# A change to a kernel

A Trainium2 kernel in Tile for eight cores. Each change is traced through the code before it is run; then its result is given, and at the end why.

## The inputs

From the reference program:

~~~python
D_MODEL = 1024
BATCH = 1
SEQ = 256
DEPTH = 2
HEAD_DIM = 64
MOBA_HEADS = D_MODEL // (2 * HEAD_DIM)
NSA_HEADS = D_MODEL // (2 * HEAD_DIM)
NSA_KV_GROUPS = 2
NSA_HPG = NSA_HEADS // NSA_KV_GROUPS
MOBA_BLOCK = 256
MOBA_TOPK = 3
CMP_LEN = 32
CMP_STRIDE = 16
SLC_BLOCK = 64
SLC_TOPN = 16
WINDOW = 512
Q_CHUNK = 128
RMS_EPS = 1e-6
NEG = -1e9
FORCE_BONUS = 1e4
MOBA_W = MOBA_HEADS * HEAD_DIM
NSA_W = NSA_HEADS * HEAD_DIM
KV_W = NSA_KV_GROUPS * HEAD_DIM
SPLITS = [MOBA_W] * 4 + [NSA_W] + [KV_W] * 6 + [3 * NSA_HEADS] + [NSA_W]
D_IN = sum(SPLITS)
kernel_name = "hybrid_moba_nsa_sandwich_adaln"
_drawn_inputs = setup_float32
def setup_float32(seed: int = 0) -> dict:
    key = jax.random.key(0)
    ks = jax.random.split(key, 16)
    L, D, dh = DEPTH, D_MODEL, HEAD_DIM
    nrm = lambda k, shape, s: jax.random.normal(k, shape, jnp.float32) * s
    return {
        "x": nrm(ks[0], (BATCH, SEQ, D), 1.0),
        "c": nrm(ks[1], (BATCH, D), 1.0),
        "w_ada": nrm(ks[2], (L, D, 3 * D), D ** -0.5),
        "b_ada": nrm(ks[3], (L, 3 * D), 0.01),
        "g_pre": 1.0 + nrm(ks[4], (L, D), 0.1),
        "g_post": 1.0 + nrm(ks[5], (L, D), 0.1),
        "w_in": nrm(ks[6], (L, D, D_IN), D ** -0.5),
        "w_out": nrm(ks[7], (L, D, D), D ** -0.5),
        "pe_k": nrm(ks[8], (L, CMP_LEN, dh), 0.1),
        "pe_v": nrm(ks[9], (L, CMP_LEN, dh), 0.1),
        "w_ck1": nrm(ks[10], (L, CMP_LEN * dh, dh), (CMP_LEN * dh) ** -0.5),
        "w_ck2": nrm(ks[11], (L, dh, dh), dh ** -0.5),
        "w_cv1": nrm(ks[12], (L, CMP_LEN * dh, dh), (CMP_LEN * dh) ** -0.5),
        "w_cv2": nrm(ks[13], (L, dh, dh), dh ** -0.5),
    }
def setup_float32(seed=0):
    import zlib
    import numpy as np
    out = dict(_drawn_inputs(seed))
    spreads = {}
    factors = {'b_ada': 3.149, 'pe_k': 8.0}
    for name, (base, spread) in spreads.items():
        noise = np.random.default_rng([zlib.crc32(name.encode()), seed]).standard_normal(out[name].shape)
        drawn = base * np.exp(spread * noise) if base else spread * noise
        out[name] = __import__('jax').numpy.asarray(drawn.astype(out[name].dtype))
    for name, factor in factors.items():
        out[name] = (out[name] * factor).astype(out[name].dtype)
    return out
def setup_inputs():
    return {k: jnp.asarray(v).astype(jnp.bfloat16) for k, v in setup_float32(0).items()}
~~~

## The kernel

This version passes the check below.

~~~python
import numpy as np
import ml_dtypes
from concourse import mybir, bass
BF = mybir.dt.bfloat16
F32 = mybir.dt.float32
ACT = mybir.ActivationFunctionType
OP = mybir.AluOpType
AX = mybir.AxisListType
NEG = -float(2 ** 30)
EPS = 1e-6
C_B = 0
C_BC = 384
C_SEL = 416
C_GM = 544
C_X = 546
TBW = 610
def input_shard_spec():
    return {
        "w_ada": (None, None, ("core_a", "core_b", "hbm")),
        "b_ada": (None, ("core_a", "core_b", "hbm")),
    }
def _tables():
    ta = np.zeros((128, 256), np.float32)
    p = np.arange(128)
    ta[p, p] = 1.0
    ta[:, 128:256] = (p[:, None] % 32 == p[None, :] % 32)
    tb = np.zeros((8, 128, TBW), np.float32)
    pos = np.arange(256)
    for c in range(8):
        sl = 2.0 ** (-(c + 1))
        t = tb[c]
        q0, q1 = pos[:128], pos[128:]
        def bias(q, k):
            return np.where(q[:, None] >= k[None, :], sl * k[None, :], NEG)
        t[:, 0:128] = bias(q0, q0)
        t[:, 128:384] = bias(q1, pos)
        kp = 16 * np.arange(15) + 31
        cb = np.full((256, 16), NEG)
        cb[:, :15] = np.where(pos[:, None] >= kp[None, :], sl * kp[None, :], NEG)
        cb[:31, 15] = 0.0
        t[:, C_BC:C_BC + 16] = cb[:128]
        t[:, C_BC + 16:C_BC + 32] = cb[128:]
        g = c // 4
        for d in range(64):
            t[d, C_SEL + 64 * g + d] = 1.0
        t[:, C_GM + g] = 0.125
        for u in range(32):
            tok = 32 * c + u
            t[tok % 128, C_X + 32 * (tok // 128) + u] = 1.0
    return ta.astype(ml_dtypes.bfloat16), tb.astype(ml_dtypes.bfloat16)
def kernel(tc, ins, outs):
    nc = tc.nc
    ta_np, tb_np = _tables()
    ta_d = nc.inline_tensor(ta_np, name="tab_a")
    tb_d = nc.inline_tensor(tb_np, name="tab_b")
    pid = nc.sync.partition_id()
    pid_g = nc.gpsimd.partition_id()
    V, S, P, G = nc.vector, nc.scalar, nc.tensor, nc.gpsimd
    SYNC = mybir.DependencyInfo(mybir.DependencyClass.Sync, mybir.DependencyReason.DATA)
    def nm_of(i):
        return (getattr(i, "ins", None) or i).name
    def gate(dma, after):
        tc.add_manual_dep(getattr(dma, "ins", None) or dma, nm_of(after), SYNC, reason="pace the loads")
    with tc.sbuf_pool(name="sbuf", bufs=1) as sb, tc.psum_pool(name="ps", bufs=1) as pp, tc.manual_schedule():
        def T(shape, dt, name):
            return sb.tile(shape, dt, name=name)
        def PS(name):
            return pp.tile([128, 512], F32, name="bank" + name)
        def PSB(name):
            return pp.tile([128, 512], F32, name="bank" + name)[:].bitcast(BF)
        ct = T([128, 8], BF, "ct")
        tabA = T([128, 256], BF, "tabA")
        tabB = T([128, TBW], BF, "tabB")
        wada = [T([128, 8, 384], BF, f"wada{l}") for l in range(2)]
        xr = T([128, 2, 1024], BF, "xr")
        rows = T([38, 128], BF, "rows")
        rowp = T([4, 2, 128], BF, "rowp")
        WKV = [T([128, 8, 99], BF, f"wkv{l}") for l in range(2)]
        WQ = [T([128, 8, 128], BF, f"wq{l}") for l in range(2)]
        WV = [T([128, 8, 128], BF, f"wv{l}") for l in range(2)]
        WZ = [T([128, 8, 128], BF, f"wz{l}") for l in range(2)]
        WC1 = [T([32, 2, 2, 4, 64], BF, f"wc1{l}") for l in range(2)]
        WC2 = [T([128, 64], BF, f"wc2{l}") for l in range(2)]
        WO = [T([128, 8, 1024], BF, f"wo{l}") for l in range(2)]
        gates = {}
        ones = T([128, 512], BF, "ones")
        V.memset(ones[:], 1.0)
        dum = T([128, 1], F32, "dum")
        S.activation(dum[:], ones[:, 0:1], ACT.Exp)
        A = nc.scalar.dma_start
        A(out=tabA[:], in_=ta_d[:, :])
        D = nc.sync.dma_start
        D(out=ct[:], in_=ins["c"][0].rearrange("(p k) -> p k", p=128))
        for a in range(2):
            D(out=xr[:, a, :], in_=ins["x"][0, 128 * a:128 * a + 128, :])
        wa = [ins["w_ada"][l].rearrange("(p k) c -> p k c", p=128) for l in range(2)]
        def ld_ada(l, h):
            return D(out=wada[l][:, 4 * h:4 * h + 4, :], in_=wa[l][:, 4 * h:4 * h + 4, :])
        ld_ada(0, 0)
        ld_ada(0, 1)
        def ld_small():
            for v, nm in enumerate(("pe_k", "pe_v")):
                src = ins[nm].rearrange("l (a i) d -> i (l a) d", a=2)[bass.ds(pid * 2, 2)]
                D(out=rowp[:, :, 64 * v:64 * v + 64], in_=src.rearrange("j q d -> q j d"))
        def seg(l, dst, base, width, k0=0, k1=8):
            wi = ins["w_in"][l].rearrange("(k p) c -> p k c", p=128)
            return D(out=dst[:, k0:k1, :], in_=wi[:, k0:k1, bass.ds(pid * width + base, width)])
        def ld_kv(l):
            seg(l, WKV[l][:, :, 64:96], 2560, 32)
            seg(l, WKV[l][:, :, 0:64], 2816, 64)
            seg(l, WKV[l][:, :, 96:99], 3328, 3)
        def ld_qk(l):
            return seg(l, WQ[l][:, :, 0:64], 0, 64), seg(l, WQ[l][:, :, 64:128], 512, 64)
        def ld_vq(l):
            return seg(l, WV[l][:, :, 0:64], 1024, 64), seg(l, WV[l][:, :, 64:128], 2048, 64)
        def ld_z(l):
            return seg(l, WZ[l][:, :, 0:64], 1536, 64), seg(l, WZ[l][:, :, 64:128], 3352, 64)
        def ld_c1(l, q=D, pd=pid):
            for v, nm in enumerate(("w_ck1", "w_cv1")):
                src = ins[nm][l].rearrange("(a r) e -> r a e", a=2)[bass.ds(pd * 128, 128)].rearrange("(x d) a e -> d a x e", d=32)
                for a in range(2):
                    q(out=WC1[l][:, v, a, :, :], in_=src[:, a])
        def ld_c2(l):
            D(out=WC2[l][0:64, :], in_=ins["w_ck2"][l])
            D(out=WC2[l][64:128, :], in_=ins["w_cv2"][l])
        def ld_o(l, q):
            i, hh = q // 2, q % 2
            src = ins["w_out"][l, 512 * hh + 256 * i:512 * hh + 256 * i + 256, :].rearrange("(k p) c -> p k c", p=64)
            return D(out=WO[l][64 * hh:64 * hh + 64, 4 * i:4 * i + 4, :], in_=src)
        def ld_tab():
            return D(out=tabB[:], in_=tb_d[bass.ds(pid, 1), :, :].rearrange("a p f -> p (a f)"))
        mhalf = T([128, 2], F32, "mhalf")
        G.memset(mhalf[:], -0.5)
        epsr = T([128, 4], F32, "epsr")
        G.memset(epsr[:], 0.0)
        G.memset(epsr[:, 0:1], EPS)
        G.memset(epsr[:, 3:4], EPS)
        Vm = [T([128, 2, 64], BF, f"vm{l}") for l in range(2)]
        Vn = [T([128, 4, 64], BF, f"vn{l}") for l in range(2)]
        Vc = [T([16, 64], BF, f"vc{l}") for l in range(2)]
        kcm = [T([64, 16], BF, f"kcm{l}") for l in range(2)]
        for l in range(2):
            G.memset(Vc[l][:], 0.0)
            G.memset(kcm[l][:], 0.0)
        ld_c1(0, nc.gpsimd.dma_start, pid_g)
        idb = tabA[:, 0:128]
        btf = T([128, 128], F32, "btf")
        gm = T([64, 2], F32, "gm")
        mod_l = [T([128, 3], F32, f"modl{l}") for l in range(2)]
        mod_e = [T([128, 8, 3], F32, f"mode{l}") for l in range(2)]
        kc_l = [T([32, 8, 32], BF, f"kcl{l}") for l in range(2)]
        kc_e = [T([32, 8, 32], BF, f"kce{l}") for l in range(2)]
        kv_l = [T([64, 256], BF, f"kvl{l}") for l in range(2)]
        kv_e = [T([64, 8, 256], BF, f"kve{l}") for l in range(2)]
        hid_l = [T([128, 8, 15], BF, f"hidl{l}") for l in range(2)]
        hid_e = [T([128, 8, 15], BF, f"hide{l}") for l in range(2)]
        yT_l = [T([128, 8, 32], BF, f"ytl{l}") for l in range(2)]
        yT_e = [T([128, 8, 32], BF, f"yte{l}") for l in range(2)]
        hT0 = T([128, 8, 256], BF, "hT0")
        h_l = [T([128, 4, 32], BF, f"hl{i}") for i in range(2)]
        h_e = [T([128, 8, 4, 32], BF, f"he{i}") for i in range(2)]
        xo_l = T([128, 256], BF, "xol")
        xo_e = T([128, 8, 256], BF, "xoe")
        def warm(n, bank="F"):
            if n:
                w = PS(bank)
                for _ in range(n):
                    P.matmul(w[:, 0:512], ones[:, 0:128], ones[:], start=True, stop=True)
        shared = [t[:] for t in (*mod_e, *kc_e, *kv_e, *hid_e, *yT_e, *h_e, xo_e)]
        nsem = len(shared) + 3
        with tc.collective(replica_groups=[list(range(8))], shared_outs=shared, sems=nsem) as cc:
            sems = list(cc.sems)
            def ag(dst, src, pat="R p f -> S p R f"):
                sem = sems.pop(0)
                n = cc.remote_dma_broadcast_einops(dst, src, remote_sem=sem, repeat=pat)
                cc.wait_inc(sem, n, acquire=[dst])
            def a2a(dst, src, pat="R p S f -> S p R f"):
                sem = sems.pop(0)
                n = cc.remote_dma_broadcast_einops(dst, src, remote_sem=sem, rearrange=pat)
                cc.wait_inc(sem, n, acquire=[dst])
            ld_kv(0)
            ld_small()
            warm(9, "H")
            cs = T([128, 8], BF, "cs")
            cth = T([128, 8], F32, "cth")
            S.activation(cth[:], ct[:], ACT.Tanh, scale=0.5)
            A(out=rows[32:38, :], in_=ins["b_ada"].rearrange("l (k p) -> (l k) p", p=128))
            A(out=rows[0:16, :], in_=ins["g_pre"].rearrange("l (k p) -> (l k) p", p=128))
            A(out=rows[16:32, :], in_=ins["g_post"].rearrange("l (k p) -> (l k) p", p=128))
            V.scalar_tensor_tensor(cth[:], cth[:], 1.0, ct[:], OP.add, OP.mult)
            V.tensor_scalar(cs[:], cth[:], 0.5, None, OP.mult)
            rT = T([128, 38], F32, "rT")
            rTb = T([32, 32], BF, "rTb")
            a_t = [T([128, 8], F32, f"a{l}") for l in range(2)]
            s_t = [None, None]
            gg = [T([128, 256], F32, f"gg{l}") for l in range(2)]
            gc = [T([128, 8], F32, f"gc{l}") for l in range(2)]
            gb = [T([128, 2, 4, 32], BF, f"gb{l}") for l in range(2)]
            mod_ps = {}
            def mod_mm(l, bank, h):
                if h == 0:
                    mod_ps[l] = PS(bank)
                for m in range(3):
                    for k in range(4 * h, 4 * h + 4):
                        gates[f"mm{l}{h}{m}"] = P.matmul(mod_ps[l][:, m:m + 1], wada[l][:, k, 128 * m:128 * m + 128], cs[:, k:k + 1], start=(k == 0 and m == 0), stop=(k == 7), skip_group_check=True)
            def mod_add(l):
                V.tensor_tensor(mod_l[l][:], mod_ps[l][:, 0:3], rT[:, 32 + 3 * l:35 + 3 * l], OP.add)
            def mod_as(l):
                e = mod_e[l][:].rearrange("p r m -> p (r m)")
                V.scalar_tensor_tensor(a_t[l][:], e[:, 8:16], 1.0, rT[:, 8 * l:8 * l + 8], OP.add, OP.mult)
                s_t[l] = e[:, 0:8]
            def mod_gb(l):
                e = mod_e[l][:].rearrange("p r m -> p (r m)")
                G.tensor_tensor(gc[l][:], e[:, 16:24], rT[:, 16 + 8 * l:24 + 8 * l], OP.mult)
                G.tensor_copy(gb[l][:], gc[l][:].rearrange("p (j h) -> p h j", h=2).unsqueeze(3).to_broadcast([128, 2, 4, 32]))
            def mod_gg(l, bank):
                ps = PS(bank)
                for hh in range(2):
                    P.matmul(ps[:, 128 * hh:128 * hh + 128], gb[l][:, hh, :, :].rearrange("p j t -> p (j t)"), idb, start=True, stop=True)
                return lambda: S.copy(gg[l][:], ps[:, 0:256])
            junk = T([128, 1024], BF, "junk")
            junk1 = T([128, 1024], BF, "junk1")
            junk2 = T([128, 256], F32, "junk2")
            ss0 = T([128, 2], F32, "ss0")
            r0v = T([128, 2], F32, "r0v")
            r0 = T([128, 2], F32, "r0")
            xn = T([128, 2, 1024], BF, "xn")
            xT = T([128, 8, 256], BF, "xT")
            V.scalar_tensor_tensor(junk1[:], xr[:, 0, :], 1.0, xr[:, 0, :], OP.mult, OP.mult, accum_out=ss0[:, 0:1])
            S.activation(junk[:], xr[:, 1, :], ACT.Square, accum_out=ss0[:, 1:2])
            for tt in range(2):
                V.tensor_scalar(r0v[:, tt:tt + 1], ss0[:, tt:tt + 1], 1.0 / 1024, EPS, OP.mult, OP.add)
                G.tensor_tensor(r0[:, tt:tt + 1], r0v[:, tt:tt + 1], mhalf[:, 0:1], OP.pow)
            G.tensor_scalar(btf[:], tabA[:, 128:256], 1.0 / 1024, None, OP.mult)
            for tt in range(2):
                V.tensor_scalar(xn[:, tt, :], xr[:, tt, :], r0[:, tt:tt + 1], None, OP.mult)
            warm(3, "H")
            tb = [PSB("F"), PSB("E"), PSB("G")]
            def x_T(tt):
                for k in range(8):
                    b, o = (tt, k) if tt == 0 else (1 + k // 4, k % 4)
                    P.transpose(tb[b][:, 128 * o:128 * o + 128], xn[:, tt, 128 * k:128 * k + 128], idb)
            mod_mm(0, "A", 0)
            x_T(0)
            ps_r = PSB("B")
            P.transpose(ps_r[:, 0:38], rows[:], idb[0:38, 0:38])
            mod_mm(0, "A", 1)
            x_T(1)
            V.tensor_copy(rT[:], ps_r[:, 0:38])
            S.copy(xT[:, :, 0:128], tb[0][:].rearrange("p (k t) -> p k t", k=8))
            mod_add(0)
            ag(mod_e[0][:], mod_l[0][:])
            gate(ld_qk(0)[0], gates["mm011"])
            seg(0, WV[0][:, :, 64:128], 2048, 64)
            seg(0, WV[0][:, :, 0:64], 1024, 64)
            ld_tab()
            ld_c2(0)
            V.tensor_copy(xT[:, 0:4, 128:256], tb[1][:, 0:512].rearrange("p (k t) -> p k t", k=4))
            S.copy(xT[:, 4:8, 128:256], tb[2][:, 0:512].rearrange("p (k t) -> p k t", k=4))
            warm(6, "H")
            mod_as(0)
            for k in range(8):
                if k in (1, 5):
                    S.activation(hT0[:, k, :], xT[:, k, :], ACT.Identity, bias=s_t[0][:, k:k + 1], scale=a_t[0][:, k:k + 1])
                elif k in (3, 7):
                    G.tensor_scalar(hT0[:, k, :], xT[:, k, :], a_t[0][:, k:k + 1], s_t[0][:, k:k + 1], OP.mult, OP.add)
                else:
                    V.tensor_scalar(hT0[:, k, :], xT[:, k, :], a_t[0][:, k:k + 1], s_t[0][:, k:k + 1], OP.mult, OP.add)
            xcur = T([128, 256], F32, "xcur0")
            h4_ = [T([128, 4, 15], F32, f"h4{l}") for l in range(2)]
            junk3 = T([128, 256], F32, "junk3")
            hb = [T([128, 1], F32, f"hb{l}") for l in range(2)]
            def mk_pe(bank):
                ps = PS(bank)
                for vh in range(4):
                    for j in range(2):
                        P.matmul(ps[0:32, 8 * vh + 4 * j:8 * vh + 4 * j + 4], rowp[:, j, 32 * vh:32 * vh + 32], idb[0:4, 0:4], start=True, stop=True)
                V.tensor_copy(rTb[:], ps[0:32, 0:32])
            def mk_hb(l, bank):
                ps = PS(bank)
                for v in range(2):
                    for x in range(8):
                        o = 16 * v + 8 * (x % 2) + 4 * ((x // 2) % 2) + 2 * l + x // 4
                        P.matmul(ps[64 * v:64 * v + 64, 0:1], WC1[l][:, v, x // 4, x % 4, :], rTb[:, o:o + 1], start=(x == 0), stop=(x == 7))
                V.tensor_copy(hb[l][:], ps[:, 0:1])
            for l in range(2):
                KO = list(range(8)) if l == 0 else [0, 2, 4, 6, 1, 3, 5, 7]
                hT = [(hT0[:, k, :] if l == 0 else h_e[k % 2][:, :, k // 2, :]) for k in range(8)]
                def proj(ps, W, lo, hi, p0=0, k0=0, k1=8):
                    for ki in range(k0, k1):
                        k = KO[ki]
                        mm = P.matmul(ps[p0:p0 + hi - lo, 0:256], W[:, k, lo:hi], hT[k], start=(ki == 0), stop=(ki == 7))
                    return mm
                ps_kv, ps_kc = PS("A"), PS("D")
                for k in KO:
                    P.matmul(ps_kv[0:64, 0:256], WKV[l][:, k, 0:64], hT[k], start=(k == KO[0]), stop=(k == KO[7]))
                    P.matmul(ps_kc[64:99, 0:256], WKV[l][:, k, 64:99], hT[k], start=(k == KO[0]), stop=(k == KO[7]))
                gates[f"kc{l}"] = V.tensor_copy(kc_l[l][:].rearrange("p s (i j) -> p s i j", j=2), ps_kc[64:96, 0:256].rearrange("p (i s j) -> p s i j", s=8, j=2))
                gates[f"kv{l}"] = S.copy(kv_l[l][:], ps_kv[0:64, 0:256])
                a2a(kc_e[l][:], kc_l[l][:])
                ag(kv_e[l][:], kv_l[l][:])
                if l == 0:
                    mod_gb(0)
                kv = kv_e[l]
                gate(ld_z(l)[0], gates[f"kc{l}"])
                ps_q, ps_k = PS("B"), PS("C")
                for k in KO:
                    P.matmul(ps_q[0:64, 0:256], WQ[l][:, k, 0:64], hT[k], start=(k == KO[0]), stop=(k == KO[7]))
                    P.matmul(ps_k[64:128, 0:256], WQ[l][:, k, 64:128], hT[k], start=(k == KO[0]), stop=(k == KO[7]))
                Qm = T([64, 256], BF, f"qm{l}")
                Km = T([64, 256], BF, f"km{l}")
                Qg = T([64, 2, 256], BF, f"qg{l}")
                vmT = T([64, 256], BF, f"vmt{l}")
                gT = T([3, 256], BF, f"gT{l}")
                S.copy(gT[:], ps_kc[96:99, 0:256])
                V.tensor_scalar(Qm[:], ps_q[0:64, 0:256], 0.125, None, OP.mult)
                S.copy(Km[:], ps_k[64:128, 0:256])
                if l == 0:
                    mk_pe("F")
                ps_v = PS("E")
                proj(ps_v, WV[l], 0, 128)
                if l == 0:
                    mk_hb(0, "F")
                if l == 0:
                    S.copy(gm[:], tabB[0:64, C_GM:C_GM + 2])
                def new_mx(nm):
                    return T([128, 2], F32, f"mx{nm}{l}"), T([128, 2], F32, f"sm{nm}{l}"), T([128, 2], F32, f"rc{nm}{l}")
                def st_bias(b):
                    s = PS(b)
                    P.matmul(s[:, 0:384], idb, tabB[:, C_B:C_B + 384], start=True, stop=False, skip_group_check=True)
                    return s
                def st_S(s, qk):
                    for i, (q, k) in enumerate(qk):
                        last = i == len(qk) - 1
                        P.matmul(s[:, 0:128], q[:, 0:128], k[:, 0:128], start=False, stop=last, skip_group_check=True)
                        P.matmul(s[:, 128:384], q[:, 128:256], k[:, 0:256], start=False, stop=last, skip_group_check=True)
                def st_max(s, mx, tt):
                    V.reduce_max(mx[0][:, tt:tt + 1], s[:, 128 * tt:128 + 256 * tt], AX.X, negate=True)
                def st_exp(s, mx, p, tt):
                    S.activation(p[:, 128 * tt:128 + 256 * tt], s[:, 128 * tt:128 + 256 * tt], ACT.Exp, bias=mx[0][:, tt:tt + 1], accum_out=mx[1][:, tt:tt + 1])
                def st_rec(mx, g=None):
                    V.reciprocal(mx[2][:], mx[1][:])
                    if g is not None:
                        V.tensor_tensor(mx[2][:], mx[2][:], g, OP.mult)
                def st_scale(mx, p, eng=V):
                    for tt in range(2):
                        ps = p[:, 128 * tt:128 + 256 * tt]
                        eng.tensor_scalar(ps, ps, mx[2][:, tt:tt + 1], None, OP.mult)
                def new_p(nm):
                    return T([128, 384], BF, f"p{nm}{l}"), T([128, 384], BF, f"pt{nm}{l}")
                def st_T(b, p):
                    t = PSB(b)
                    for i in range(3):
                        P.transpose(t[:, 128 * i:128 * i + 128], p[:, 128 * i:128 * i + 128], idb)
                    return t
                def st_PV(o, pt, v0, v1, first, last):
                    P.matmul(o[:, 0:256], v0, pt[:, 0:256], start=first, stop=False, skip_group_check=True)
                    P.matmul(o[:, 128:256], v1, pt[:, 256:384], start=False, stop=last, skip_group_check=True)
                mx_m, mx_0, mx_1, mx_c = new_mx("m"), new_mx("n0"), new_mx("n1"), new_mx("c")
                (p_m, pt_m), (p_0, pt_0), (p_1, pt_1) = new_p("m"), new_p("n0"), new_p("n1")
                ps_h = PS("B")
                kcv = kc_e[l][:].rearrange("p (v g h) (i j) -> p v g h i j", v=2, g=2, j=2)
                for v in range(2):
                    for x in range(8):
                        a, jj, h = x // 4, (x // 2) % 2, x % 2
                        gates[f"hm{l}"] = P.matmul(ps_h[64 * v:64 * v + 64, 0:30], WC1[l][:, v, a, x % 4, :], kcv[:, v, :, h, a:a + 15, jj], start=(x == 0), stop=(x == 7))
                s_m = st_bias("G")
                st_S(s_m, [(Qm, Km)])
                S.activation(Qg[:, 0, :], ps_v[64:128, 0:256], ACT.Copy, scale=gm[:, 0:1])
                gates[f"hid{l}"] = S.activation(
                    hid_l[l][:].rearrange("p (g r) t -> p g r t", g=2),
                    ps_h[:, 0:30].rearrange("p (g t) -> p g t", g=2).unsqueeze(2).to_broadcast([128, 2, 4, 15]),
                    ACT.Identity, bias=hb[l][:])
                a2a(hid_e[l][:], hid_l[l][:])
                S.activation(Qg[:, 1, :], ps_v[64:128, 0:256], ACT.Copy, scale=gm[:, 1:2])
                st_max(s_m, mx_m, 0)
                st_max(s_m, mx_m, 1)
                V.tensor_copy(vmT[:], ps_v[0:64, 0:256])
                for i in range(4):
                    r = ld_o(l, i)
                    if i == 0:
                        gate(r, gates[f"hm{l}"])
                s_0 = st_bias("H")
                s_1 = st_bias("D")
                st_exp(s_m, mx_m, p_m, 0)
                st_exp(s_m, mx_m, p_m, 1)
                Kn = lambda q: [(Qg[:, g, :], kv[:, 2 * q + g, :]) for g in range(2)]
                st_S(s_0, Kn(0))
                st_S(s_1, Kn(2))
                st_max(s_0, mx_0, 0)
                st_max(s_0, mx_0, 1)
                ps_t = PSB("C")
                for tt in range(2):
                    P.transpose(ps_t[:, 64 * tt:64 * tt + 64], vmT[:, 128 * tt:128 * tt + 128], idb[0:64, 0:64])
                st_max(s_1, mx_1, 0)
                st_max(s_1, mx_1, 1)
                ps_g = PS("A")
                for tt in range(2):
                    P.matmul(ps_g[:, 256 + 3 * tt:259 + 3 * tt], gT[:, 128 * tt:128 * tt + 128], idb[0:3, 0:3], start=True, stop=True)
                for b in range(2):
                    for tt in range(2):
                        for g in range(2):
                            P.matmul(ps_g[:, 128 * b + 64 * tt:128 * b + 64 * tt + 64], kv[:, 2 + 4 * b + g, 128 * tt:128 * tt + 128], tabB[0:64, C_SEL + 64 * g:C_SEL + 64 * g + 64], start=(g == 0), stop=(g == 1))
                st_exp(s_0, mx_0, p_0, 0)
                gt = T([128, 2, 3], F32, f"gt{l}")
                S.activation(gt[:], ps_g[:, 256:262].rearrange("p (t j) -> p t j", t=2), ACT.Tanh, scale=0.5)
                st_exp(s_0, mx_0, p_0, 1)
                st_exp(s_1, mx_1, p_1, 0)
                ps_z = PS("E")
                proj(ps_z, WZ[l], 0, 128)
                hx = T([128, 15], F32, f"hx{l}")
                h2 = T([128, 15], F32, f"h2{l}")
                hg = T([128, 15], BF, f"hg{l}")
                h4 = T([128, 4, 15], F32, f"h4{l}")
                G.tensor_tensor(h4[:], hid_e[l][:, 0:4, :], hid_e[l][:, 4:8, :], OP.add)
                G.tensor_tensor(h4[:, 0:2, :], h4[:, 0:2, :], h4[:, 2:4, :], OP.add)
                G.tensor_tensor(hx[:], h4[:, 0, :], h4[:, 1, :], OP.add)
                G.tensor_tensor(h2[:], hx[:], hx[:], OP.mult)
                G.tensor_scalar(h2[:], h2[:], 0.044715, 1.0, OP.mult, OP.add)
                G.tensor_tensor(h2[:], h2[:], hx[:], OP.mult)
                V.tensor_scalar(Vm[l][:], ps_t[:, 0:128].rearrange("p (t d) -> p t d", t=2), 0.5, None, OP.mult)
                st_rec(mx_m)
                V.tensor_scalar(gt[:], gt[:], 1.0, 0.25, OP.add, OP.mult)
                st_scale(mx_m, p_m, G)
                st_rec(mx_0, gt[:, :, 1])
                st_scale(mx_0, p_0)
                S.activation(h2[:], h2[:], ACT.Tanh, scale=0.7978845608028654)
                st_exp(s_1, mx_1, p_1, 1)
                V.scalar_tensor_tensor(hg[:], h2[:], 1.0, hx[:], OP.add, OP.mult)
                t_0 = st_T("G", p_0)
                ps_c = PS("B")
                P.matmul(ps_c[0:64, 0:15], WC2[l][0:64, :], hg[0:64, :], start=True, stop=True)
                P.matmul(ps_c[0:15, 64:128], hg[64:128, :], WC2[l][64:128, :], start=True, stop=True)
                st_rec(mx_1, gt[:, :, 2])
                V.tensor_scalar(kcm[l][:, 0:15], ps_c[0:64, 0:15], 0.5, None, OP.mult)
                S.copy(Vn[l][:], ps_g[:, 0:256].rearrange("p (a d) -> p a d", a=4))
                warm(1, "D")
                s_c = PS("C")
                P.matmul(s_c[:, 0:32], idb, tabB[:, C_BC:C_BC + 32], start=True, stop=False, skip_group_check=True)
                for tt in range(2):
                    for g in range(2):
                        P.matmul(s_c[:, 16 * tt:16 * tt + 16], Qg[:, g, 128 * tt:128 * tt + 128], kcm[l][:], start=False, stop=(tt == 1 and g == 1), skip_group_check=True)
                t_m = st_T("F", p_m)
                warm(1, "D")
                S.copy(pt_0[:], t_0[:, 0:384])
                sz = T([128, 256], F32, f"sz{l}")
                S.activation(sz[:], ps_z[:, 0:256], ACT.Tanh, scale=0.5)
                V.reduce_max(mx_c[0][:], s_c[:, 0:32].rearrange("p (t f) -> p t f", t=2), AX.X, negate=True)
                p_c = T([128, 2, 16], BF, f"pc{l}")
                pt_c = T([16, 256], BF, f"ptc{l}")
                for tt in range(2):
                    S.activation(p_c[:, tt, :], s_c[:, 16 * tt:16 * tt + 16], ACT.Exp, bias=mx_c[0][:, tt:tt + 1], accum_out=mx_c[1][:, tt:tt + 1])
                V.tensor_scalar(Vc[l][0:15, :], ps_c[0:15, 64:128], 0.5, None, OP.mult)
                st_scale(mx_1, p_1)
                V.scalar_tensor_tensor(sz[:], sz[:], 1.0, ps_z[:, 0:256], OP.add, OP.mult)
                S.copy(pt_m[:], t_m[:, 0:384])
                t_1 = st_T("H", p_1)
                V.reciprocal(mx_c[2][:], mx_c[1][:])
                V.tensor_tensor(p_c[:], p_c[:], gt[:, :, 0].unsqueeze(2).to_broadcast([128, 2, 16]), OP.mult)
                V.tensor_tensor(p_c[:], p_c[:], mx_c[2][:].unsqueeze(2).to_broadcast([128, 2, 16]), OP.mult)
                S.copy(pt_1[:], t_1[:, 0:384])
                o = PS("A")
                o_m, o_n = o[0:64, 0:256], o[64:128, 0:256]
                st_PV(o_m, pt_m, Vm[l][:, 0, :], Vm[l][:, 1, :], True, True)
                st_PV(o_n, pt_0, Vn[l][:, 0, :], Vn[l][:, 1, :], True, False)
                t_c = PSB("D")
                for tt in range(2):
                    P.transpose(t_c[0:16, 128 * tt:128 * tt + 128], p_c[:, tt, :], idb)
                V.tensor_copy(pt_c[:], t_c[0:16, 0:256])
                st_PV(o_n, pt_1, Vn[l][:, 2, :], Vn[l][:, 3, :], False, False)
                gates[f"yt{l}"] = P.matmul(o_n, Vc[l][:], pt_c[:], start=False, stop=True, skip_group_check=True)
                if l == 0:
                    ps_x = PS("D")
                    for tt in range(2):
                        for j in range(4):
                            P.matmul(ps_x[32 * j:32 * j + 32, 0:256], tabB[:, C_X + 32 * tt:C_X + 32 * tt + 32], xr[:, tt, 256 * j:256 * j + 256], start=(tt == 0), stop=(tt == 1))
                if l == 0:
                    ev_gg = mod_gg(0, "B")
                V.tensor_tensor(yT_l[l][:].rearrange("p a b -> p (a b)"), o[:, 0:256], sz[:], OP.mult)
                a2a(yT_e[l][:], yT_l[l][:])
                if l == 0:
                    gate(ld_ada(1, 0), gates["yt0"])
                    ld_ada(1, 1)
                    ld_kv(1)
                    ld_qk(1)
                    ld_c1(1)
                    ld_c2(1)
                    seg(1, WV[1][:, :, 64:128], 2048, 64)
                    S.copy(xcur[:], ps_x[:, 0:256])
                    ev_gg()
                    sx = T([128, 1], F32, "sx0")
                    S.activation(junk[:, 0:256], xcur[:], ACT.Square, accum_out=sx[:])
                    warm(1)
                else:
                    warm(4)
                ps_o = PS("C")
                for k in range(8):
                    for j in range(4):
                        P.matmul(ps_o[32 * j:32 * j + 32, 0:256], yT_e[l][:, k, :], WO[l][:, k, 256 * j:256 * j + 256], start=(k == 0), stop=(k == 7))
                t1 = T([128, 256], F32, f"t1{l}")
                stt = T([128, 4], F32, f"stt{l}")
                st2 = T([128, 4], F32, f"st2{l}")
                rp = T([128, 1], F32, f"rp{l}")
                ns = 4 if l == 0 else 1
                if l == 0:
                    V.tensor_tensor(t1[:], ps_o[:, 0:256], gg[l][:], OP.mult)
                    S.activation(junk[:, 0:256], ps_o[:, 0:256], ACT.Square, accum_out=stt[:, 0:1])
                    G.tensor_copy(stt[:, 3:4], sx[:])
                    V.scalar_tensor_tensor(junk2[:], xcur[:], 2.0, t1[:], OP.mult, OP.mult, accum_out=stt[:, 1:2])
                    S.activation(junk3[:], t1[:], ACT.Square, accum_out=stt[:, 2:3])
                else:
                    S.activation(junk[:, 0:256], ps_o[:, 0:256], ACT.Square, accum_out=stt[:, 0:1])
                    V.tensor_tensor(t1[:], ps_o[:, 0:256], gg[l][:], OP.mult)
                if l == 0:
                    warm(1)
                    mod_mm(1, "A", 0)
                ps = PS("G")
                P.matmul(ps[:, 0:ns], btf[:], stt[:, 0:ns], start=True, stop=True)
                V.tensor_tensor(st2[:, 0:ns], ps[:, 0:ns], epsr[:, 0:ns], OP.add)
                G.tensor_tensor(rp[:], st2[:, 0:1], mhalf[:, 0:1], OP.pow)
                if l == 0:
                    mod_mm(1, "A", 1)
                    mod_add(1)
                    ag(mod_e[1][:], mod_l[1][:])
                    warm(4)
                    u1 = T([128, 1], F32, "u1")
                    r1 = T([128, 1], F32, "r1")
                    dg = T([128, 128], BF, "dg")
                    V.scalar_tensor_tensor(u1[:], st2[:, 2:3], rp[:], st2[:, 1:2], OP.mult, OP.add)
                    V.scalar_tensor_tensor(u1[:], u1[:], rp[:], st2[:, 3:4], OP.mult, OP.add)
                    G.tensor_tensor(r1[:], u1[:], mhalf[:, 0:1], OP.pow)
                    xn1 = T([128, 256], F32, "xn1")
                    hb1 = T([128, 256], BF, "hb1")
                    V.scalar_tensor_tensor(xn1[:], t1[:], rp[:], xcur[:], OP.mult, OP.add)
                    S.copy(hb1[:], xn1[:])
                    xcur = xn1
                    V.tensor_scalar(dg[:], idb, r1[:], None, OP.mult)
                    ps_t = [PS("E"), PS("H")]
                    for hh in range(2):
                        P.matmul(ps_t[hh][:, 0:128], hb1[:, 128 * hh:128 * hh + 128], dg[:], start=True, stop=True)
                    mod_as(1)
                    tmp = [T([128, 4, 32], F32, f"tmp{hh}") for hh in range(2)]
                    bc = lambda v, hh: v.rearrange("p (j h) -> p h j", h=2)[:, hh, :].unsqueeze(2).to_broadcast([128, 4, 32])
                    for hh in range(2):
                        V.tensor_tensor(tmp[hh][:], ps_t[hh][:, 0:128].rearrange("p (j t) -> p j t", j=4), bc(a_t[1][:], hh), OP.mult)
                    for hh in range(2):
                        gates["hl"] = V.tensor_tensor(h_l[hh][:], tmp[hh][:], bc(s_t[1], hh), OP.add)
                        ag(h_e[hh][:].rearrange("p r k t -> p r (k t)"), h_l[hh][:].rearrange("p k t -> p (k t)"))
                    gate(seg(1, WV[1][:, :, 0:64], 1024, 64), gates["hl"])
                    mod_gb(1)
                    warm(3)
                    mk_hb(1, "A")
                    mod_gg(1, "C")()
                    warm(1)
                else:
                    V.scalar_tensor_tensor(xo_l[:], t1[:], rp[:], xcur[:], OP.mult, OP.add)
                    for q in range(4):
                        sl = slice(32 * q, 32 * q + 32)
                        ag(xo_e[sl], xo_l[sl, :])
        for j in range(4):
            eng = nc.sync if j % 2 == 0 else nc.scalar
            eng.dma_start(out=outs[0][0].rearrange("(r t) f -> t r f", t=32)[:, :, 256 * j:256 * j + 256], in_=xo_e[32 * j:32 * j + 32, :, :])
~~~

## The check

Each version is built for the chip and then run in the instruction-level simulator with its race detector on. The run must end, and the outputs must be finite and agree with the reference within bounds. A version can fail by a data race, a semaphore race, a deadlock, NaN or inf, wrong values, a read of memory that it has not written, or a refusal by the build. The simulator fills memory that was never written with NaN and refuses most reads of bytes that still belong to an earlier tile. Tile gives a tile its slot at its first write; tiles of one tag take their slots in the order in which the code first writes them, while other ready work may be reordered; a deadlock over slots is found when the kernel is built.

## Change 1, to the kernel above

~~~diff
--- before.py
+++ after.py
@@ -55,6 +55,7 @@
     tb_d = nc.inline_tensor(tb_np, name="tab_b")
     pid = nc.sync.partition_id()
     pid_g = nc.gpsimd.partition_id()
+    pid_a = nc.scalar.partition_id()
     V, S, P, G = nc.vector, nc.scalar, nc.tensor, nc.gpsimd
     SYNC = mybir.DependencyInfo(mybir.DependencyClass.Sync, mybir.DependencyReason.DATA)
     def nm_of(i):
@@ -100,8 +101,8 @@
         ld_ada(0, 1)
         def ld_small():
             for v, nm in enumerate(("pe_k", "pe_v")):
-                src = ins[nm].rearrange("l (a i) d -> i (l a) d", a=2)[bass.ds(pid * 2, 2)]
-                D(out=rowp[:, :, 64 * v:64 * v + 64], in_=src.rearrange("j q d -> q j d"))
+                src = ins[nm].rearrange("l (a i) d -> i (l a) d", a=2)[bass.ds(pid_a * 2, 2)]
+                A(out=rowp[:, :, 64 * v:64 * v + 64], in_=src.rearrange("j q d -> q j d"))
         def seg(l, dst, base, width, k0=0, k1=8):
             wi = ins["w_in"][l].rearrange("(k p) c -> p k c", p=128)
             return D(out=dst[:, k0:k1, :], in_=wi[:, k0:k1, bass.ds(pid * width + base, width)])
@@ -179,7 +180,6 @@
                 n = cc.remote_dma_broadcast_einops(dst, src, remote_sem=sem, rearrange=pat)
                 cc.wait_inc(sem, n, acquire=[dst])
             ld_kv(0)
-            ld_small()
             warm(9, "H")
             cs = T([128, 8], BF, "cs")
             cth = T([128, 8], F32, "cth")
@@ -187,6 +187,7 @@
             A(out=rows[32:38, :], in_=ins["b_ada"].rearrange("l (k p) -> (l k) p", p=128))
             A(out=rows[0:16, :], in_=ins["g_pre"].rearrange("l (k p) -> (l k) p", p=128))
             A(out=rows[16:32, :], in_=ins["g_post"].rearrange("l (k p) -> (l k) p", p=128))
+            ld_small()
             V.scalar_tensor_tensor(cth[:], cth[:], 1.0, ct[:], OP.add, OP.mult)
             V.tensor_scalar(cs[:], cth[:], 0.5, None, OP.mult)
             rT = T([128, 38], F32, "rT")
@@ -257,7 +258,23 @@
             ld_c2(0)
             V.tensor_copy(xT[:, 0:4, 128:256], tb[1][:, 0:512].rearrange("p (k t) -> p k t", k=4))
             S.copy(xT[:, 4:8, 128:256], tb[2][:, 0:512].rearrange("p (k t) -> p k t", k=4))
-            warm(6, "H")
+            hb = [T([128, 1], F32, f"hb{l}") for l in range(2)]
+            def mk_pe(bank):
+                ps = PS(bank)
+                for vh in range(4):
+                    for j in range(2):
+                        P.matmul(ps[0:32, 8 * vh + 4 * j:8 * vh + 4 * j + 4], rowp[:, j, 32 * vh:32 * vh + 32], idb[0:4, 0:4], start=True, stop=True)
+                S.copy(rTb[:], ps[0:32, 0:32])
+            def mk_hb(l, bank):
+                ps = PS(bank)
+                for v in range(2):
+                    for x in range(8):
+                        o = 16 * v + 8 * (x % 2) + 4 * ((x // 2) % 2) + 2 * l + x // 4
+                        P.matmul(ps[64 * v:64 * v + 64, 0:1], WC1[l][:, v, x // 4, x % 4, :], rTb[:, o:o + 1], start=(x == 0), stop=(x == 7))
+                return lambda: V.tensor_copy(hb[l][:], ps[:, 0:1])
+            mk_pe("D")
+            warm(1, "H")
+            ev_hb = mk_hb(0, "D")
             mod_as(0)
             for k in range(8):
                 if k in (1, 5):
@@ -269,20 +286,6 @@
             xcur = T([128, 256], F32, "xcur0")
             h4_ = [T([128, 4, 15], F32, f"h4{l}") for l in range(2)]
             junk3 = T([128, 256], F32, "junk3")
-            hb = [T([128, 1], F32, f"hb{l}") for l in range(2)]
-            def mk_pe(bank):
-                ps = PS(bank)
-                for vh in range(4):
-                    for j in range(2):
-                        P.matmul(ps[0:32, 8 * vh + 4 * j:8 * vh + 4 * j + 4], rowp[:, j, 32 * vh:32 * vh + 32], idb[0:4, 0:4], start=True, stop=True)
-                V.tensor_copy(rTb[:], ps[0:32, 0:32])
-            def mk_hb(l, bank):
-                ps = PS(bank)
-                for v in range(2):
-                    for x in range(8):
-                        o = 16 * v + 8 * (x % 2) + 4 * ((x // 2) % 2) + 2 * l + x // 4
-                        P.matmul(ps[64 * v:64 * v + 64, 0:1], WC1[l][:, v, x // 4, x % 4, :], rTb[:, o:o + 1], start=(x == 0), stop=(x == 7))
-                V.tensor_copy(hb[l][:], ps[:, 0:1])
             for l in range(2):
                 KO = list(range(8)) if l == 0 else [0, 2, 4, 6, 1, 3, 5, 7]
                 hT = [(hT0[:, k, :] if l == 0 else h_e[k % 2][:, :, k // 2, :]) for k in range(8)]
@@ -296,6 +299,8 @@
                     P.matmul(ps_kv[0:64, 0:256], WKV[l][:, k, 0:64], hT[k], start=(k == KO[0]), stop=(k == KO[7]))
                     P.matmul(ps_kc[64:99, 0:256], WKV[l][:, k, 64:99], hT[k], start=(k == KO[0]), stop=(k == KO[7]))
                 gates[f"kc{l}"] = V.tensor_copy(kc_l[l][:].rearrange("p s (i j) -> p s i j", j=2), ps_kc[64:96, 0:256].rearrange("p (i s j) -> p s i j", s=8, j=2))
+                if l == 0:
+                    ev_hb()
                 gates[f"kv{l}"] = S.copy(kv_l[l][:], ps_kv[0:64, 0:256])
                 a2a(kc_e[l][:], kc_l[l][:])
                 ag(kv_e[l][:], kv_l[l][:])
@@ -315,12 +320,8 @@
                 S.copy(gT[:], ps_kc[96:99, 0:256])
                 V.tensor_scalar(Qm[:], ps_q[0:64, 0:256], 0.125, None, OP.mult)
                 S.copy(Km[:], ps_k[64:128, 0:256])
-                if l == 0:
-                    mk_pe("F")
                 ps_v = PS("E")
                 proj(ps_v, WV[l], 0, 128)
-                if l == 0:
-                    mk_hb(0, "F")
                 if l == 0:
                     S.copy(gm[:], tabB[0:64, C_GM:C_GM + 2])
                 def new_mx(nm):
@@ -405,9 +406,8 @@
                 gt = T([128, 2, 3], F32, f"gt{l}")
                 S.activation(gt[:], ps_g[:, 256:262].rearrange("p (t j) -> p t j", t=2), ACT.Tanh, scale=0.5)
                 st_exp(s_0, mx_0, p_0, 1)
-                st_exp(s_1, mx_1, p_1, 0)
                 ps_z = PS("E")
-                proj(ps_z, WZ[l], 0, 128)
+                proj(ps_z, WZ[l], 0, 128, 0, 0, 4)
                 hx = T([128, 15], F32, f"hx{l}")
                 h2 = T([128, 15], F32, f"h2{l}")
                 hg = T([128, 15], BF, f"hg{l}")
@@ -418,55 +418,55 @@
                 G.tensor_tensor(h2[:], hx[:], hx[:], OP.mult)
                 G.tensor_scalar(h2[:], h2[:], 0.044715, 1.0, OP.mult, OP.add)
                 G.tensor_tensor(h2[:], h2[:], hx[:], OP.mult)
+                S.activation(h2[:], h2[:], ACT.Tanh, scale=0.7978845608028654)
+                st_exp(s_1, mx_1, p_1, 0)
+                st_exp(s_1, mx_1, p_1, 1)
                 V.tensor_scalar(Vm[l][:], ps_t[:, 0:128].rearrange("p (t d) -> p t d", t=2), 0.5, None, OP.mult)
                 st_rec(mx_m)
                 V.tensor_scalar(gt[:], gt[:], 1.0, 0.25, OP.add, OP.mult)
                 st_scale(mx_m, p_m, G)
                 st_rec(mx_0, gt[:, :, 1])
+                V.scalar_tensor_tensor(hg[:], h2[:], 1.0, hx[:], OP.add, OP.mult)
                 st_scale(mx_0, p_0)
-                S.activation(h2[:], h2[:], ACT.Tanh, scale=0.7978845608028654)
-                st_exp(s_1, mx_1, p_1, 1)
-                V.scalar_tensor_tensor(hg[:], h2[:], 1.0, hx[:], OP.add, OP.mult)
-                t_0 = st_T("G", p_0)
                 ps_c = PS("B")
                 P.matmul(ps_c[0:64, 0:15], WC2[l][0:64, :], hg[0:64, :], start=True, stop=True)
                 P.matmul(ps_c[0:15, 64:128], hg[64:128, :], WC2[l][64:128, :], start=True, stop=True)
-                st_rec(mx_1, gt[:, :, 2])
                 V.tensor_scalar(kcm[l][:, 0:15], ps_c[0:64, 0:15], 0.5, None, OP.mult)
-                S.copy(Vn[l][:], ps_g[:, 0:256].rearrange("p (a d) -> p a d", a=4))
-                warm(1, "D")
+                V.tensor_scalar(Vc[l][0:15, :], ps_c[0:15, 64:128], 0.5, None, OP.mult)
                 s_c = PS("C")
                 P.matmul(s_c[:, 0:32], idb, tabB[:, C_BC:C_BC + 32], start=True, stop=False, skip_group_check=True)
+                t_0 = st_T("G", p_0)
                 for tt in range(2):
                     for g in range(2):
                         P.matmul(s_c[:, 16 * tt:16 * tt + 16], Qg[:, g, 128 * tt:128 * tt + 128], kcm[l][:], start=False, stop=(tt == 1 and g == 1), skip_group_check=True)
+                S.copy(Vn[l][:], ps_g[:, 0:256].rearrange("p (a d) -> p a d", a=4))
+                proj(ps_z, WZ[l], 0, 128, 0, 4, 8)
                 t_m = st_T("F", p_m)
-                warm(1, "D")
-                S.copy(pt_0[:], t_0[:, 0:384])
-                sz = T([128, 256], F32, f"sz{l}")
-                S.activation(sz[:], ps_z[:, 0:256], ACT.Tanh, scale=0.5)
+                st_rec(mx_1, gt[:, :, 2])
                 V.reduce_max(mx_c[0][:], s_c[:, 0:32].rearrange("p (t f) -> p t f", t=2), AX.X, negate=True)
                 p_c = T([128, 2, 16], BF, f"pc{l}")
                 pt_c = T([16, 256], BF, f"ptc{l}")
                 for tt in range(2):
                     S.activation(p_c[:, tt, :], s_c[:, 16 * tt:16 * tt + 16], ACT.Exp, bias=mx_c[0][:, tt:tt + 1], accum_out=mx_c[1][:, tt:tt + 1])
-                V.tensor_scalar(Vc[l][0:15, :], ps_c[0:15, 64:128], 0.5, None, OP.mult)
                 st_scale(mx_1, p_1)
-                V.scalar_tensor_tensor(sz[:], sz[:], 1.0, ps_z[:, 0:256], OP.add, OP.mult)
-                S.copy(pt_m[:], t_m[:, 0:384])
+                sz = T([128, 256], F32, f"sz{l}")
+                S.activation(sz[:], ps_z[:, 0:256], ACT.Tanh, scale=0.5)
+                V.tensor_copy(pt_0[:], t_0[:, 0:384])
                 t_1 = st_T("H", p_1)
                 V.reciprocal(mx_c[2][:], mx_c[1][:])
                 V.tensor_tensor(p_c[:], p_c[:], gt[:, :, 0].unsqueeze(2).to_broadcast([128, 2, 16]), OP.mult)
                 V.tensor_tensor(p_c[:], p_c[:], mx_c[2][:].unsqueeze(2).to_broadcast([128, 2, 16]), OP.mult)
+                S.copy(pt_m[:], t_m[:, 0:384])
                 S.copy(pt_1[:], t_1[:, 0:384])
+                V.scalar_tensor_tensor(sz[:], sz[:], 1.0, ps_z[:, 0:256], OP.add, OP.mult)
                 o = PS("A")
                 o_m, o_n = o[0:64, 0:256], o[64:128, 0:256]
-                st_PV(o_m, pt_m, Vm[l][:, 0, :], Vm[l][:, 1, :], True, True)
                 st_PV(o_n, pt_0, Vn[l][:, 0, :], Vn[l][:, 1, :], True, False)
                 t_c = PSB("D")
                 for tt in range(2):
                     P.transpose(t_c[0:16, 128 * tt:128 * tt + 128], p_c[:, tt, :], idb)
                 V.tensor_copy(pt_c[:], t_c[0:16, 0:256])
+                st_PV(o_m, pt_m, Vm[l][:, 0, :], Vm[l][:, 1, :], True, True)
                 st_PV(o_n, pt_1, Vn[l][:, 2, :], Vn[l][:, 3, :], False, False)
                 gates[f"yt{l}"] = P.matmul(o_n, Vc[l][:], pt_c[:], start=False, stop=True, skip_group_check=True)
                 if l == 0:
@@ -522,7 +522,7 @@
                     mod_mm(1, "A", 1)
                     mod_add(1)
                     ag(mod_e[1][:], mod_l[1][:])
-                    warm(4)
+                    warm(5)
                     u1 = T([128, 1], F32, "u1")
                     r1 = T([128, 1], F32, "r1")
                     dg = T([128, 128], BF, "dg")
@@ -549,9 +549,9 @@
                     gate(seg(1, WV[1][:, :, 0:64], 1024, 64), gates["hl"])
                     mod_gb(1)
                     warm(3)
-                    mk_hb(1, "A")
+                    mk_hb(1, "A")()
                     mod_gg(1, "C")()
-                    warm(1)
+                    warm(2)
                 else:
                     V.scalar_tensor_tensor(xo_l[:], t1[:], rp[:], xcur[:], OP.mult, OP.add)
                     for q in range(4):
~~~

### Trace

1. The diff, hunk by hunk.
   - `pid_a = nc.scalar.partition_id()` is a new value on the scalar queue.
   - `ld_small` moves from `D`/`pid` to `A`/`pid_a`, writing `rowp` [4, 2, 128].
   - The `ld_small()` call moves behind the three `rows` loads.
   - `warm(6, "H")` becomes `mk_pe("D")`, `warm(1, "H")`, `ev_hb = mk_hb(0, "D")`. `mk_pe` now evicts with `S.copy` into `rTb`, and `mk_hb` returns its eviction as a lambda. The old definitions go.
   - In the layer loop, `ev_hb()` is called after the `kc` copy, for l = 0.
   - The old `mk_pe("F")` and `mk_hb(0, "F")` calls go.
   - `proj(ps_z, ...)` splits into k 0..3 and 4..7, bank E.
   - The tanh on `h2`, `hg`, `Vc`, `t_0`, `Vn`, `sz`, `pt_0`, `pt_m`, `o_m` and the two `s_1` exps move; two `warm(1, "D")` go.
   - `warm(4)` becomes 5; `mk_hb(1, "A")()`; `warm(1)` becomes 2.

2. `pid_a` and `ld_small`. The slice is `bass.ds(pid_a * 2, 2)` on the axis `i` of 16; core 0 takes 0..1 and core 7 takes 14..15, in range. The value is made on the scalar engine and used by a scalar-issued DMA, so it lives on the issuing engine. Each DMA writes `rowp[:, :, 64v:64v+64]`: 4 partitions, 2 rows, 64 columns, for v = 0 and 1, so all 128 columns are written. `rowp` is read only in `mk_pe`, which is still behind the load in the code; Tile attaches the wait. No cast and no transpose occurs, and the Trainium skill, in its DMA page, allows a plain DMA from ACT.

3. Names. `rTb` is created after `cs`, ahead of the moved `mk_pe`. `hb` is created in the moved block before `mk_hb`. `WC1[0]` is filled by `ld_c1(0, nc.gpsimd.dma_start, pid_g)` far earlier, all four (v, a) parts. The index `o` for l = 0 peaks at 16 + 8 + 4 + 0 + 1 = 29, below 32. The columns of `rTb` come from eight groups of four, 8·3 + 4·1 + 4 = 32, so `S.copy(rTb[:], ps[0:32, 0:32])` reads only written columns. This place closes.

4. Bank D around `mk_pe` and `mk_hb`. `PS(name)` takes a tile named `"bank" + name` from a pool with `bufs=1`, so bankD has one slot. First tile, D1: `mk_pe("D")` writes it with eight matmuls and `S.copy` reads it. Second tile, D2: `mk_hb(0, "D")` writes column 0 on partitions 0..63 and 64..127 with sixteen matmuls. D2's first write waits for D1's reader on the scalar engine, which comes earlier in the code and depends only on D1. That handover is sound.

5. Who reads D2? The only reader is `lambda: V.tensor_copy(hb[l][:], ps[:, 0:1])`, kept as `ev_hb`. Question: is it issued before bankD is taken again? The layer loop at l = 0 opens with `ps_kv, ps_kc = PS("A"), PS("D")`. The `KO` loop then writes `ps_kc[64:99, 0:256]` with `start=(k == KO[0])`. That is a third tile, D3, on the same tag. After the loop come, in order:
   - `gates["kc0"] = V.tensor_copy(kc_l..., ps_kc[64:96, ...])`, which reads D3;
   - `if l == 0: ev_hb()`, which reads D2.
   So the last access of D2 stands behind D3's first write and behind D3's first read.

6. The waits, traced. `k = 0`: the first `ps_kc` matmul needs the slot of bankD, which D2 holds until its accessors have finished. D2's accessors are sixteen matmuls and the `ev_hb` copy on the vector engine. `k = 7`: the last `ps_kc` matmul follows the first on TensorE. The `kc` copy needs that last matmul. The `ev_hb` copy is behind the `kc` copy on the vector engine, whose queue the Trainium skill gives as strict FIFO.
   The circle is: `ps_kc` matmul waits for the release of D2; the release waits for `ev_hb`; `ev_hb` waits behind the `kc` copy; the `kc` copy waits for the `ps_kc` matmul.

7. Could something open the circle? A second slot would, but `bufs=1` is set on `pp`, and eight names A to H already fill the eight 2 KiB banks. Reordering `ev_hb` ahead of the `kc` copy on the vector queue would also open it, but the block runs under `tc.manual_schedule()`, which keeps the written order as its name says. A different bank for D2 is ruled out by the literal `"D"`. Partition ranges do not help: D3 uses partitions 64..98, but the slot is the whole tile, and D2 spans 128 partitions. The circle stays, independent of timing or data.

8. Is deferred eviction elsewhere in the code alike? `ev_gg = mod_gg(0, "B")` is evicted by `ev_gg()` after the `yT` exchange starts; between the two, no `PS("B")` or `PSB("B")` is written, so that deferral has no circle. `mk_hb(1, "A")()` evicts at once, and the next use of A is in layer 1.

9. The split of `ps_z`. `proj(ps_z, WZ[l], 0, 128, 0, 0, 4)` gives ki 0..3 with start at ki = 0; the second call gives ki 4..7 with stop at ki = 7. Bank E sees no other writer between them, so the group holds. `sz` reads `ps_z` behind both calls.

10. The moved tail. `h2` passes tanh after the GpSimd chain, and `hg` follows it on the vector engine; `ps_c` follows `hg`. `Vc` reads `ps_c` before bank B is taken again for `mod_gg`. `s_c` on C comes behind the `Vm` read of `ps_t`. `t_0` on G follows the two exps of `s_m`. `t_c` on D follows both exps of `s_1`. In bank A, `o_n` starts on partitions 64..127 and `o_m` later on 0..63; the zero region of a starting matmul covers only the quadrants it writes, by the Trainium skill's PSUM page, so `o_m` clears nothing of `o_n`. `pt_0` moves to the vector engine, a PSUM read into SBUF, which is legal. These close.

11. Weighing. The one fault is the bankD circle of steps 5 to 7, and it is met on every schedule, before layer 0's first exchange. The remaining changes hold. Since a deadlock over slots is found when the kernel is built, the forecast is that the build stops on the wait of the first `ps_kc` matmul for the slot that `ev_hb` still holds.

Verdict before the run: it deadlocks (chance of passing: 4 in 100).

### Result

The version deadlocked.

~~~text
concourse.bass_interp.DeadlockException: Deadlock detected!
Tile bankD_353 (needed by I-355, InstMatmult from kernel.py::300) is waiting for a slot of tag 'bankD' (without tag= or offset=, a tile's tag is its name) of pool 'ps' (bufs=1); all of that tag's slots are held by bankD_322.
If the tiles on a line above must be live at the same time, raise bufs= for their tag or give some of them another tag.
Core 0, ins I-356, InstMatmult from kernel.py::299 deadlocked waiting for instruction I-355, InstMatmult from kernel.py::300 to start in instruction I-356
Core 0, ins I-357, InstMatmult from kernel.py::300 deadlocked waiting for instruction I-356, InstMatmult from kernel.py::299 to start in instruction I-357
Core 0, ins I-357, InstMatmult from kernel.py::300 deadlocked waiting for instruction I-355, InstMatmult from kernel.py::300 to start in instruction I-357
Core 0, ins I-358, InstMatmult from kernel.py::299 deadlocked waiting for instruction I-356, InstMatmult from kernel.py::299 to start in instruction I-358
Core 0, ins I-358, InstMatmult from kernel.py::299 deadlocked waiting for instruction I-357, InstMatmult from kernel.py::300 to start in instruction I-358
Core 0, ins I-359, InstMatmult from kernel.py::300 deadlocked waiting for instruction I-358, InstMatmult from kernel.py::299 to start in instruction I-359
Core 0, ins I-359, InstMatmult from kernel.py::300 deadlocked waiting for instruction I-357, InstMatmult from kernel.py::300 to start in instruction I-359
Core 0, ins I-360, InstMatmult from kernel.py::299 deadlocked waiting for instruction I-358, InstMatmult from kernel.py::299 to start in instruction I-360
Core 0, ins I-361, InstMatmult from kernel.py::300 deadlocked waiting for instruction I-359, InstMatmult from kernels/tile_own_2
~~~

## Trying a fix

Steps 5 to 7 found this circle. bankD_353 is the `ps_kc` tile, needed by I-355 at line 300; bankD_322 is the `mk_hb` tile that `ev_hb` still reads. The deferred copy needs a bank not retaken before it: F, until `t_m`.

~~~diff
--- before.py
+++ after.py
@@ -273,7 +273,7 @@
                         P.matmul(ps[64 * v:64 * v + 64, 0:1], WC1[l][:, v, x // 4, x % 4, :], rTb[:, o:o + 1], start=(x == 0), stop=(x == 7))
                 return lambda: V.tensor_copy(hb[l][:], ps[:, 0:1])
-            mk_pe("D")
+            mk_pe("F")
             warm(1, "H")
-            ev_hb = mk_hb(0, "D")
+            ev_hb = mk_hb(0, "F")
             mod_as(0)
             for k in range(8):
~~~

Bank F is released by the `xT` copy of `tb[0]`, which stands earlier, and is next written by `t_m`, far behind `ev_hb()`. So `ps_kc` no longer waits for the deferred copy. No bank is added. The risk is a fault hidden behind the build stop, in the moved attention tail or the scalar loads; each later bank handover has its readers written earlier, so a pass is likely. Chance of passing: 90 in 100.

The patched version passed the check.

The pass confirms that moving both small tiles from bank D to F ends the deadlock, and that the rest of the change passes with it; no hunk was tested alone, and the patched version was not run on a chip. It cures the fault without undoing the deferred copy. In exchange, `mk_pe` now waits for the `xT` copy of `tb[0]`. The run does not show which of the two moves was needed; by steps 4 to 6 it is the move of the `mk_hb` tile, since the `mk_pe` tile is read at once.

## Why change 1 failed

The deciding rule comes from the code and from the way Tile releases a tile: with `bufs=1` a tag has one slot, and the slot frees only after the last access of the tile that holds it. Before the change, `mk_hb` evicted its own tile, on bank F, before any reuse of the tag, so no reader was left to be issued later.

On a chip. The build stops while the instructions are being ordered, so no program exists and nothing reaches a chip.

The trace in hindsight. The forecast was right. Steps 5 and 6 decided it, and they hold: the only reader of the `mk_hb` tile is issued after the first write of the next tile of its tag.

Step 7 leaned on a guess, that `tc.manual_schedule()` "keeps the written order as its name says"; no printed line defines it, though the message is consistent with it. Step 11 places the circle "before layer 0's first exchange"; that fits only the exchanges inside the layer loop, since `ag(mod_e[0][:], mod_l[0][:])` is written before `mk_pe`. Its "on every schedule" rests on that guess of step 7 too: as step 7 says, an order with `ev_hb` ahead of the `kc` copy would open the circle.

The patched version keeps the scalar-queue `ld_small`, the split `ps_z` and the reordered tail, so its pass supports steps 2, 9 and 10 as far as the check goes.

To carry over. When a change turns an immediate PSUM eviction into a deferred one, list each later tile of the same tag up to the deferred call. With `bufs=1`, a tile of that tag first written before that call must not be one whose first write the call has to wait for, whether directly or through any chain of data waits and queue order.
